# A change to a kernel

A Trainium2 kernel in raw Bass. Each change is traced through the code before it is run; then its result is given, and at the end why.

## The inputs

From the reference program:

~~~python
D_MODEL = 1024
BATCH = 1
SEQ = 512
DEPTH = 2
CHUNK = 64
Q_BLOCK = 128
HEAD_DIM = 64
N_HEADS_DIFF = 4
DIFF_V_DIM = 2 * HEAD_DIM
N_HEADS_SB = 8
N_HEADS_FOX = 8
W_DIFF = N_HEADS_DIFF * DIFF_V_DIM
W_SB = N_HEADS_SB * HEAD_DIM
W_FOX = N_HEADS_FOX * HEAD_DIM
D_MIX = W_DIFF + W_SB + W_FOX
ROT_DIM = HEAD_DIM // 4
ROPE_THETA = 500000.0
NORM_EPS = 1e-6
IN_SPLITS = [W_DIFF, W_DIFF, W_DIFF, W_DIFF,
             W_SB, W_SB, W_SB, W_SB,
             W_FOX, W_FOX, W_FOX, W_FOX,
             N_HEADS_FOX]
D_IN = sum(IN_SPLITS)
GRID_W = 64
CTX_LEN = 256
N_MIXERS = 4
EPS = 1e-6
NEG_INF = -1e30
F32 = jnp.float32
HY_ORDER = 2
HY_SHORT = 3
HY_EMB = 33
HY_FFN = 64
HY_FAST_DECAY = 0.3
HY_SLOW_DECAY = 1.5
HY_TARGET = 1e-2
HY_SHIFT = 0.05
SW_HQ = 16
SW_HKV = 4
SW_REP = SW_HQ // SW_HKV
SW_HD = 64
SW_WINDOW = 128
SW_BLOCK = SW_WINDOW
ROPE_BASE = 10000.0
GD_H = 8
GD_DK = 128
GD_DV = 128
GD_QK = GD_H * GD_DK
GD_V = GD_H * GD_DV
GD_CONV = 3
GD_CHUNK = 64
def setup_inputs(seed=0):
    out = dict(first_inputs(seed))
    for name, value in second_inputs(seed + 1).items():
        if name != "x":
            out[name + "_2"] = value
    return out
def setup_inputs(seed=0):
    import zlib
    import numpy as np
    out = dict(_drawn_inputs(seed))
    spreads = {}
    factors = {'diff_subln': 3.566,
     'ctx_2': 4.753,
     'ada_b_2': 3.944,
     'norm1_w_2': 8.0,
     'norm2_w_2': 39.707,
     'final_norm_w_2': 8.675,
     'hy_b_in_2': 7.938,
     'hy_short_b_2': 7.566,
     'hy_ffn_b1_2': 5.915,
     'hy_ffn_b2_2': 4.331,
     'hy_sin_freq_2': 8.0,
     'hy_b_out_2': 64.0,
     'sw_sink_2': 8.0}
    for name, (base, spread) in spreads.items():
        noise = np.random.default_rng([zlib.crc32(name.encode()), seed]).standard_normal(out[name].shape)
        drawn = base * np.exp(spread * noise) if base else spread * noise
        out[name] = jnp.asarray(drawn.astype(out[name].dtype))
    for name, factor in factors.items():
        out[name] = (out[name] * factor).astype(out[name].dtype)
    return out
~~~

## The kernel

This version passes the check below. Parts that the changes do not touch are left out, as marked.

~~~python
from contextlib import ExitStack
import math
import numpy as np
import concourse.bass as bass
from concourse import mybir
F32 = mybir.dt.float32
BF16 = mybir.dt.bfloat16
U32 = mybir.dt.uint32
ALU = mybir.AluOpType
ACT = mybir.ActivationFunctionType
AX_X = mybir.AxisListType.X
P = 128
D = 1024
KD = D // P
T = 512
TC = 256
DEPTH = 2
# ... lines 18 to 23 left out
TWO_PI = 2 * math.pi
WSLOTS = 6
# ... lines 26 to 36 left out
N_LV = _cols(LAYER_COLS, [("g_pre", KD), ("g_post", KD), ("subln", 1), ("lam_vec", 4), ("f_bias", 1),
                          ("lam_init", 1), ("one_minus", 1), ("ada_b", 48)])
N_GV = _cols(GLOBAL_COLS, [("norm1", 2 * KD), ("norm2", 2 * KD), ("final", KD),
# ... lines 40 to 53 left out
    two = lambda a: np.concatenate([a, a], axis=0)
# ... lines 55 to 62 left out
    for n, L in (("l", T), ("c", TC)):
        half = L // 2
# ... lines 65 to 78 left out
        tt = np.linspace(0.0, 1.0, L, dtype=np.float32)[:, None]
# ... lines 80 to 96 left out
    def take(self, n):
        a = self.at
        self.at += n
        return a
# ... lines 101 to 111 left out
        self.counts = {}
        self.last = None
        sems.phase = 0
    def mark(self, sem=None):
        sem = sem or f"{self.name}_step"
        self.counts[sem] = self.counts.get(sem, 0) + 1
        self.last = (self.sems[sem], self.counts[sem])
        return self.sems[sem]
def end_phase(A):
    if A.last:
        A.e.wait_ge(*A.last)
    if A.sems.phase:
        A.e.wait_ge(A.sems["cleared"], A.sems.phase)
    A.e.sem_inc(A.sems["arrived"], 1)
    A.sems.phase += 1
    A.e.wait_ge(A.sems["arrived"], 3 * A.sems.phase)
    A.counts = {}
    A.last = None
# ... lines 130 to 145 left out
def build(nc, a, out):
    with ExitStack() as ctx:
        S = Sems()
# ... lines 149 to 152 left out
        S["w_used"] = ctx.enter_context(nc.semaphore("w_used"))
# ... lines 154 to 168 left out
        ID_, ON_, GV_, LV_, LS_, MOD_ = (total.take(P), total.take(P), total.take(N_GV), total.take(N_LV),
# ... lines 170 to 172 left out
        AR_ = total.at
        AR_END = 57040
        M = ctx.enter_context(nc.sbuf_tensor("mem", [P, AR_END], F32))
        ps = ctx.enter_context(nc.psum_tensor("ps", [P, 8, 512], F32))
        def v(at, *dims, p=P, p0=0):
            n = int(np.prod(dims))
            x = M[p0:p0 + p, at:at + n]
            if len(dims) == 2:
                x = x.rearrange("p (a b) -> p a b", b=dims[1])
            if len(dims) == 3:
                x = x.rearrange("p (a b c) -> p a b c", b=dims[1], c=dims[2])
            return x
# ... lines 185 to 196 left out
        MISC = v(MISC_, 96)
# ... lines 198 to 200 left out
        def gv(name, i=0, n=1, p=P):
            at = GV_ + GLOBAL_COLS[name][0] + i
            return M[0:p, at:at + n]
# ... lines 204 to 212 left out
        mm = nc.tensor.matmul
        tr = nc.tensor.transpose
        act = nc.scalar.activation
        tt, ts, stt = nc.vector.tensor_tensor, nc.vector.tensor_scalar, nc.vector.scalar_tensor_tensor
# ... lines 217 to 235 left out
            def get(self, extra=0):
                s = self.get_half(extra)
                self.get_half(extra + 1)
                return s
            def next(self, halves=2):
                self.n += halves
            def done(self, pe, halves=2):
                self.e.wait_ge(*pe.last)
                self.e.sem_inc(S["w_used"], halves)
                self.n += halves
        N_HYB = 2 * (12 + 3)
        MOD_SLOTS = 24
        MOD_FIRST = 20
        H_PHASES = 3
# ... lines 250 to 252 left out
        BEFORE_FIRST = DEPTH * N_HYB + sum(HY_SLOTS)
        FIRST_RING = [(BEFORE_FIRST + i) % WSLOTS for i in range(WSLOTS)] + list(range(WSLOTS + 2, WSLOTS + 7)) + [LATE, WSLOTS + 1]
        FIRST_OPEN = PHASES_TO_SWA - 2
        PLACE = [n % 4 for n in range(DEPTH * N_HYB)] + [n % WSLOTS for n in range(DEPTH * N_HYB, BEFORE_FIRST)]
# ... lines 257 to 268 left out
        LANDED, FREED, seen = [], [], {}
# ... lines 270 to 313 left out
        def act_norm(A, src, sq, rs, n, bank, turn, loads=(), summed=False):
# ... lines 315 to 328 left out
        def pe_sums(bank, x, start, stop, at=0):
            groups = x.shape[-1] // P
            rows = P // groups
# ... lines 332 to 335 left out
        def pe_spread(A, rs, n, banks, at=0):
            rows = P // (n // P)
            for g, bank in enumerate(banks):
                m = mm(ps[:, bank, at:at + P], ONES[rows * g:rows * g + 1, :], rs[rows * g:rows * g + 1, 0:P],
                       start=True, stop=True)
            m.then_inc(A.mark("spread"), 1)
# ... lines 342 to 345 left out
        def pe_norm(A, sq, rs, n, bank, turn, banks=None):
            for k in range(KD):
                A.e.wait_ge(S["squares_v" if k % 2 else "squares"], (turn - 1) * 4 + k // 2 + 1)
                m = pe_sums(bank, sq[:, k, :], k == 0, k == KD - 1)
            m.then_inc(A.mark("stat"), 1)
            if banks:
                A.e.wait_ge(S["inverted"], turn)
                pe_spread(A, rs, n, banks)
# ... lines 354 to 366 left out
        RIGHT = [v(RIGHT_ + i * 1024, 4, 256) for i in range(4)]
        LEFT = [v(at, 4, P) for at in [HT_ + 4096 + i * 512 for i in range(4)] + [LEFT_, LEFT_ + 512]]
        WIDE_LEFT = [v(at, 4, 256) for at in (HT_ + 4096, HT_ + 5120, LEFT_)]
# ... lines 370 to 381 left out
        HK = [(kind, which, t) for kind in range(3) for which in "qkvg" for t in range(4)]
        SEVEN = [4 * c + t for c in (1, 3, 4, 5, 7, 8, 9, 11) for t in (0, 2)]
# ... lines 384 to 425 left out
        def quarter(s, t, i, j):
            return Wc[s][:, 4 * j:4 * j + 4, (t + i) * P:(t + i + 1) * P]
        def right(i, j):
            return HTL[:, 4 * i:4 * i + 4, 256 * j:256 * j + 256]
        def left(pair, i):
            return LEFT[(4 * pair + i) % 6]
        def pool_hyb_proj(A, l):
            gp = nc.gpsimd.tensor_tensor
# ... lines 434 to 444 left out
            for j in BLOCKS:
# ... lines 446 to 452 left out
                else:
                    pair = SEVEN.index(j)
                    x, places = [left(pair, i) for i in range(4)], [((4 * pair + i) % 6,) for i in range(4)]
                    w = lambda i, k: quarter(s, t, i, k)
                SUMS = ((w(1, 0), w(1, 1), ALU.add, 2), (x[0], w(0, 0), ALU.subtract, 1),
# ... lines 458 to 465 left out
        def pe_seven(A, l, j, s):
            first = 4 * BLOCKS.index(j)
            if j in SEVEN_V:
                SL = [WIDE_LEFT[i] for i in (1, 2, 0, 2)]
                w = lambda i, k: wide_quarter(s, i, k)
            else:
                SL = [left(SEVEN.index(j), i) for i in range(4)]
                w = lambda i, k: quarter(s, j % 4, i, k)
            PRODUCTS = ((w(0, 0), right(0, 0), 0), (SL[1], RIGHT[1], 2), (SL[0], RIGHT[0], 0), (SL[2], RIGHT[2], 3),
# ... lines 475 to 502 left out
        def act_seven_last(A, l, j):
            if HK[j][1] in "gq":
                fn, scale = {"g": (ACT.Silu, 1.0), "q": (ACT.Copy, 0.125)}[HK[j][1]]
# ... lines 506 to 508 left out
        def dve_seven(A, l, j):
            def add(out, unit, x, sem="product_read"):
                A.e.wait_ge(S["product"], PRODUCT_NO[unit])
                tt(out, seven(l, unit), x, ALU.add).then_inc(A.mark(sem), 1)
            for unit in products_of(j):
                _, i, u = unit
                C = corners(j, u)
# ... lines 516 to 761 left out
        HEADS = [(kind, pair) for kind in range(3) for pair in range(4)]
        UN = [(kind, pair, i) for kind, pair in HEADS for i in range(NQ)]
# ... lines 764 to 770 left out
        def pe_attn(A):
            for s in range(len(UN) + LAG):
                if s < len(UN):
                    kind, pair, i = UN[s]
# ... lines 775 to 788 left out
                if s >= LAG:
                    u = s - LAG
                    kind, pair, i = UN[u]
                    done = u - 1 if kind == 0 else u
# ... lines 793 to 805 left out
        def pe_pv(A, hh):
            kind, pair = HEADS[hh]
# ... lines 808 to 818 left out
        def act_attn(A):
            mxn = 0
            for s in range(len(UN) + LAG):
                if s >= LAG:
                    u = s - LAG
                    kind, pair, i = UN[u]
# ... lines 825 to 830 left out
                    src = ps[:, b:b + n, 0:(i + 1) * P].rearrange("p c (j q) -> p c j q", q=P)
                    act(dst, src, ACT.Copy).then_inc(A.mark("turned_out"), 1)
                if s < len(UN):
                    kind, pair, i = UN[s]
# ... lines 835 to 850 left out
        def dve_attn(A):
            def evac_o(hh):
                kind, pair = HEADS[hh]
# ... lines 854 to 862 left out
            for s in range(len(UN) + LAG + 1):
                if s < len(UN):
                    kind, pair, i = UN[s]
# ... lines 866 to 871 left out
                if 1 <= s <= len(UN):
                    u = s - 1
                    kind, pair, i = UN[u]
# ... lines 875 to 951 left out
        def pe_post_stat(A, k):
# ... lines 953 to 956 left out
            if k == KD - 1:
                m.then_inc(A.mark("stat"), 1)
# ... lines 959 to 962 left out
        def act_hyb_out(A, l):
            if l == DEPTH - 1:
                A.e.dma_start(CT, a["ctx"]).then_inc(S["const_in"], 16)
# ... lines 966 to 968 left out
            A.e.wait_ge(S["stat"], 1)
# ... lines 970 to 974 left out
            A.e.wait_ge(S["stat"], 2)
            act_root(A, RS[:, 0:P], ps[:, 0, 0:P], D)
            for k in range(KD):
                A.e.wait_ge(S["b_ready"], k + 1)
                act(SQ[:, k, :], XT[:, k, :], ACT.Square).then_inc(A.mark("squares"), 1)
                if l + 1 < DEPTH:
                    gain = LS_ + (l + 1) * N_LV + LAYER_COLS["g_pre"][0] + k
                    act(EARLY[:, k, :], XT[:, k, :], ACT.Copy, scale=M[:, gain:gain + 1]).then_inc(A.mark("f_ready"), 1)
            if l == DEPTH - 1:
                A.e.wait_ge(S["const_in"], 16)
            end_phase(A)
        def dve_hyb_out(A):
# ... lines 987 to 989 left out
            for h in range(4):
                q = blocks(QT[:, h, :])
                stt(q, q, SMALL[:, 8:9], spread(HEAD_BANKS, h * P), ALU.mult, ALU.mult).then_inc(A.mark(), 1)
                A.e.wait_ge(*A.last)
                tt(GT[:, h, :], GT[:, h, :], QT[:, h, :], ALU.mult).then_inc(A.mark("h_ready"), 1)
# ... lines 995 to 999 left out
            for k in range(KD):
                stt(blocks(YS[:, k, :]), blocks(YS[:, k, :]), lv("g_post", k), spread(POST_BANKS), ALU.mult, ALU.mult)\
                    .then_inc(A.mark(), 1)
                scaled = A.last
                if k:
                    tt(XT[:, k - 1, :], XT[:, k - 1, :], YS[:, k - 1, :], ALU.add).then_inc(A.mark("b_ready"), 1)
                A.e.wait_ge(*scaled)
            tt(XT[:, KD - 1, :], XT[:, KD - 1, :], YS[:, KD - 1, :], ALU.add).then_inc(A.mark("b_ready"), 1)
            end_phase(A)
        def side(n):
            return (T, XT, HTL) if n == 0 else (TC, CT, v(HT_ + KD * T, KD, TC))
        def act_mod_norm(A, n, sq, rs, layer, which, turn, bank=7, loads=(), summed=False):
            L, X, H = side(n)
            act_norm(A, X, sq, rs, L, bank, turn, loads, summed)
            for k in range(KD):
                A.e.wait_ge(S["scaled"], (turn - 1) * KD + k + 1)
                act(H[:, k, :], H[:, k, :], ACT.Identity, bias=mod(layer, which, k, n)).then_inc(A.mark("h_ready"), 1)
        def dve_mod_norm(A, n, sq, rs, layer, which, norm, turn, banks, summed=False):
            L, X, H = side(n)
            sc = v(MOD_ + layer * 96, 48, 2)[:, (which + 1) * KD:(which + 2) * KD, n]
            g = MISC[:, 40:48]
            if not summed:
                dve_squares(A, X, sq)
            stt(g, sc, 1.0, gv(norm, layer * KD, KD), ALU.add, ALU.mult).then_inc(A.mark(), 1)
            dve_invert(A, rs, turn)
            A.e.wait_ge(S["spread"], turn)
            for k in range(KD):
                stt(blocks(H[:, k, :]), blocks(X[:, k, :]), g[:, k:k + 1], spread(banks), ALU.mult, ALU.mult)\
                    .then_inc(A.mark("scaled"), 1)
            A.e.wait_ge(*A.last)
        ym = Map(AR_)
# ... lines 1031 to 1036 stand in the diff
        HEP, HEM, HOM, HOP = 2, 3, 1, 0
        FILTER_OF = (HEP, HEM, HOM, HOP)
        DATA_OF = (0, 1, 1, 0)
        class Hy:
            def __init__(s, n):
# ... lines 1042 to 1045 left out
                s.norm_banks = ((2, 3, 4, 5), (2, 3))[n]
                s.ne = L // P // 2
                s.U3_ = U3_ + 4096 * n
                s.U3 = v(s.U3_, 24, L)
                s.FWD = v(FWD_, 4, s.ne * s.H).rearrange("p a (t f) -> p a t f", f=s.H)
                s.INV = v(INV_, 4, s.ne * (s.H + 1)).rearrange("p a (f t) -> p a f t", t=s.H + 1)
                s.SIN_DC = v(INV_ + 2 * s.ne * (s.H + 1), s.H + 2)
                s.HE = v(HE_, 4, s.ne * 512).rearrange("p a (t n) -> p a t n", n=512)
                s.H2, s.HR = v(H2_, L + 1), v(HR_, L + 1)
                other = (HT_, HT_ + 2048)[n]
                s.KS = [v(KS_, 4 * s.ne, 512), v(other, 4 * s.ne, 512)]
# ... lines 1057 to 1063 stand in the diff
        CX_HE = [v(at, 4, 512) for at in (HE_, HE_ + 2048)]
        CX_FOLD = v(INV_ + 516, 8, TC // 2).rearrange("p (a b) t -> p a b t", a=2)
        OUT_TMP = [v(U3_ + 10240 + 512 * i, 512) for i in range(4)]
        W3_AT, FB_AT = (W3_, FWD_ + 512), (FB_, FWD_ + 1024)
        OUT_BIAS, OUT_BIAS_C = MISC[:, 48:56], MISC[:, 24:32]
        def window_slot(e, y, n, j):
            at = DEPTH * N_HYB + sum(HY_SLOTS[:y.n]) + 12 + n * y.ne + j
            e.wait_ge(S[f"w_in{PLACE[at]}"], LANDED[at])
            return v(SLOT_AT[PLACE[at]], 4, 512)
        def load_filter_out(e, sem, n, at=0):
            c, o = UNITS[n]
            for d in range(2):
                lo = o * 2048 + d * 1024 + c * 512
                e.dma_start(v(W3_AT[at], 512, p=64, p0=64 * d), a["hy_ffn_w3_2"][:, lo:lo + 512]).then_inc(sem, 16)
            e.dma_start(v(FB_AT[at], 512, p=1), a["hy_filter_bias_2"][o:o + 1, c * 512:(c + 1) * 512]).then_inc(sem, 16)
        def pe_filter(A, y, j, m, bank, at=0):
            r = 64 * (m % 2)
            lo = j * P
            h = (y.H2, y.H2, y.HR, y.HR)[m]
            lo += (0, 1, 1, 0)[m]
            mm(ps[:, bank, :], h[r:r + 64, lo:lo + P], v(W3_AT[at], 512, p=64, p0=r), start=True, stop=True)\
                .then_inc(A.mark("filter_full"), 1)
        def dve_filter(A, y, n, j, done, bank, biased=None):
            w = window_slot(A.e, y, n, j)
            for m in range(4):
                A.e.wait_ge(S["filter_full"], done + m + 1)
                tt(y.HE[:, m, j, :], ps[:, bank + m, :], w[:, m, :], ALU.mult).then_inc(A.mark("filter_used"), 1)
            if j == 0:
                A.e.wait_ge(*A.last)
                tt(y.HE[0:1, 0, 0, :], y.HE[0:1, 0, 0, :], FB, ALU.add).then_inc(A.mark(biased), 1)
        def dve_filter_fold(A, y, j, half):
            ra, rb, rc, rd = (y.HE[:, m, j, :] for m in range(4))
            x0, x1 = y.Q[:, 0, :], y.Q[:, 1, :]
            A.e.wait_ge(*A.last)
            if half == 0:
                tt(x0, ra, rb, ALU.add).then_inc(A.mark(), 1)
                tt(x1, ra, rb, ALU.subtract).then_inc(A.mark(), 1)
                A.e.wait_ge(*A.last)
                tt(ra, rc, rd, ALU.add).then_inc(A.mark(), 1)
                tt(rb, rc, rd, ALU.subtract).then_inc(A.mark(), 1)
            else:
                tt(rc, x0, ra, ALU.add).then_inc(A.mark(), 1)
                tt(rd, x0, ra, ALU.subtract).then_inc(A.mark(), 1)
# ... lines 1107 to 1119 stand in the diff
            for j in range(24):
                A.e.wait_ge(S["psum_full"], j + 1)
                if j >= 2:
                    A.e.wait_ge(S["dve_out"], j - 1)
                if j == 0:
                    A.e.wait_ge(S["d_ready"], 1)
                act(y.UT[j % 2][:, 1:L + 1], ps[:, j % 4, 0:L], ACT.Identity, bias=gv("hy_b_in", j)).then_inc(A.mark("act_out"), 1)
# ... lines 1127 to 1144 stand in the diff
                    s = st.get()
                if j >= 4:
                    A.e.wait_ge(S["act_out"], j - 3)
                for k in range(KD):
                    if j == 0:
                        A.e.wait_ge(S["h_ready"], k + 1)
                    m = mm(ps[:, j % 4, 0:L], Wc[s][:, k, (j % 4) * P:(j % 4 + 1) * P], H[:, k, :],
                           start=(k == 0), stop=(k == KD - 1))
                    if k == 0 and j % 4 == 0 and j:
                        m.then_inc(S["w_used"], 2)
                m.then_inc(A.mark("psum_full"), 1)
                if j == 0:
                    A.e.wait_ge(S["const_in"], 16 * 5)
                    mm(ps[0:64, 6, 0:L], v(FB_, 64, p=33), v(HR_, L, p=33), start=True, stop=True).then_inc(A.mark("e_ready"), 1)
                if j == 1:
                    A.e.wait_ge(S["c_ready"], 1)
                    mm(ps[:, 5, 0:L], v(FB_ + 64, P, p=64), v(H2_, L, p=64), start=True, stop=True).then_inc(A.mark("e_ready"), 1)
                for t in range(y.ne):
                    if j == FILTER_AT[t]:
                        if t == 0:
                            A.e.wait_ge(S["const_in"], 16 * 8)
                            A.e.wait_ge(S["i_ready"], 1)
                        for m in range(4):
                            if t:
                                A.e.wait_ge(S["filter_used"], m + 1)
                            pe_filter(A, y, t, m, 4 + m)
                if j == 23:
                    st.done(A)
                elif j % 4 == 3:
# ... lines 1174 to 1211 stand in the diff
            for j in range(24):
                u, o = y.UT[j % 2], y.U3[:, j, :]
                A.e.wait_ge(S["act_out"], j + 1)
                ts(o, u[:, 1:L + 1], gv("hy_sw", 24 + j), gv("hy_sb", j), ALU.mult, ALU.add).then_inc(A.mark(), 1)
                A.e.wait_ge(*A.last)
                stt(o, u[:, 0:L], gv("hy_sw", j), o, ALU.mult, ALU.add).then_inc(A.mark(), 1)
                A.e.wait_ge(*A.last)
                stt(o, u[:, 2:L + 2], gv("hy_sw", 48 + j), o, ALU.mult, ALU.add).then_inc(A.mark("dve_out"), 1)
                for t in range(y.ne):
                    if j == FILTER_AT[t] + 1:
                        dve_filter(A, y, 0, t, 4 * t, 4)
                        dve_filter_fold(A, y, t, 0)
                        dve_filter_fold(A, y, t, 1)
            end_phase(A)
        LAST = len(UNITS) - 1
        def pe_hy_b(A, y, st):
            ne = y.ne
            def spectrum(n):
                A.e.wait_ge(S["filter_folded"], ne * n)
                A.e.sem_inc(S["w_used"], ne)
# ... lines 1232 to 1242 left out
            def filters(n):
                A.e.wait_ge(S["filter_in"], 48 * n)
                for j in range(ne):
                    for m in range(4):
                        if j:
                            A.e.wait_ge(S["filter_used"], 4 * (ne * (n - 1) + j - 1) + m + 1)
                        else:
                            A.e.wait_ge(S["act_out"], 4 * ne * n - 3 + m)
                        pe_filter(A, y, j, m, m)
            def turn(n):
                A.e.wait_ge(S["data_folded"], n + 1)
                for j in range(2 * ne):
                    A.e.wait_ge(S["filter_used" if n < LAST else "act_out"], 4 * ne * (n + 1) - 3 + j)
# ... lines 1256 to 1258 left out
            def data(n):
                c, o = UNITS[n]
                A.e.wait_ge(S["turned_out"], 2 * ne * (n + 1))
                for i in range(2 * ne):
                    if n and i < 2:
                        A.e.wait_ge(S["o_out"], 4 * n - 1 + i)
                    if i >= 2:
                        A.e.wait_ge(S["product_read"], 2 * ne * n + i - 1)
# ... lines 1267 to 1272 left out
                    m.then_inc(A.mark("c_ready"), 1)
            def inverse(n):
                KS = y.KS[n % 2]
                for b in range(4):
# ... lines 1277 to 1279 left out
                    if b == 0:
                        A.e.wait_ge(S["product_read"], 2 * ne * (n + 1) - 1)
                    if b >= 2:
                        A.e.wait_ge(S["o_out"], 4 * n + b - 1)
                    for i in range(2 * ne):
# ... lines 1285 to 1288 left out
                        sine, lo, hi = (y.SIN_DC, 0, y.H + 2) if i == 0 else (y.INV[:, 2 + kind, g, 1:], 1, y.H + 1)
# ... lines 1290 to 1303 left out
        def act_hy_b(A, y):
            ne = y.ne
            load_filter_out(A.e, S["filter_in"], 1)
            for n in range(-1, LAST + 1):
                if n < LAST:
# ... lines 1309 to 1311 left out
                    for i in range(4 * ne):
                        A.e.wait_ge(S["psum_full"], 4 * ne * (n + 1) + i + 1)
                        act(KS[:, i, :], ps[:, i % 4, :], ACT.Copy,
                            scale=gv("dft_" + y.tag, 0 if i in (0, 2 * ne) else 1)).then_inc(A.mark("act_out"), 1)
# ... lines 1316 to 1396 left out
        def pe_ctx_b(A, st):
            H = CX.H
# ... lines 1399 to 1416 left out
                A.e.sem_inc(S["w_used"], 1)
# ... lines 1418 to 1481 left out
        def act_ctx_b(A):
            H = CX.H
# ... lines 1484 to 1523 left out
        def dve_ctx_b(A):
            L, H = CX.L, CX.H
# ... lines 1526 to 1613 left out
        def pool_ctx_b(A):
            gp = nc.gpsimd.tensor_tensor
# ... lines 1616 to 1629 left out
        one = Map(AR_)
# ... lines 1631 to 1642 left out
        class Moe:
# ... lines 1644 to 1701 left out
            def plan(s):
# ... lines 1703 to 1708 left out
                for e in range(N_EXP):
                    pair = e // 2
# ... lines 1711 to 1747 left out
        def dve_top(A, m_, n, row, turn, done, after_rounds=None, after_count=None):
# ... lines 1749 to 1791 left out
        def pe_gate_stat(A, m_, z, ks, ready):
            L, _, H = side(z)
            rows = P // (L // P)
# ... lines 1795 to 1832 left out
        def pe_gate_rows(A, z, groups, done):
            H = side(z)[2]
# ... lines 1835 to 1865 left out
        def dve_gate_gain(A, m_):
            for z in m_.sides:
                scale = v(MOD_ + 96 * m_.layer, 48, 2)[:, 4 * KD:5 * KD, z]
# ... lines 1869 to 1883 left out
            nc.vector.tensor_copy(RINV[z], turned[:, :, 0]).then_inc(A.mark("e_ready"), 1)
# ... lines 1885 to 2207 left out
        def act_second_gate(A, m_):
            H = side(0)[2]
# ... lines 2210 to 2293 left out
        def act_aux(A, m_, spot):
            for n in m_.spots.get(spot, ()):
# ... lines 2296 to 2300 left out
                if kind == "x" and m_.ctx:
                    u, half = j // 2, j % 2
# ... lines 2303 to 2307 left out
                elif kind == "x":
                    for d in range(2):
                        ins = act(m_.XS[i % 2][:, 2 * j + d, :, 0:CAP_L],
                                  ps[:, bank, m_.wide * d:m_.wide * (d + 1)].rearrange("p (e s) -> p e s", s=CAP_L), ACT.Identity,
                                  bias=m_.shift(2 * j + d, 0))
                        ins.then_inc(A.mark("aux_act" if d else None), 1)
                elif kind == "xc":
                    for d in range(2):
                        ins = act(m_.XS[i % 2][:, 2 * j + d, :, CAP_L:],
                                  ps[:, bank, P * d:P * d + P].rearrange("p (e s) -> p e s", s=CAP_C), ACT.Identity,
                                  bias=m_.shift(2 * j + d, 1))
# ... lines 2319 to 2321 left out
        def dve_aux(A, m_, spot):
            for n in m_.spots.get(spot, ()):
# ... lines 2324 to 2332 left out
                elif kind == "i":
                    copy = nc.vector.tensor_copy
                    for u in range(2):
                        for r in range(2):
                            e, at = 4 * i + 2 * u + r, 18 * u
                            rows = ps[64 * r:64 * r + 64, bank, :]
# ... lines 2339 to 2463 left out
                    A.e.sem_inc(S["w_used"], 2)
# ... lines 2465 to 2529 left out
        def dve_moe_d(A, m_):
# ... lines 2531 to 2535 left out
            def product(e):
# ... lines 2537 to 2547 left out
            def scale(group):
# ... lines 2549 to 2621 left out
        def act_sw_a(A):
            e = A.e
            loads = ((v(AX_, 1024), a["k_axial"]), (v(OS_, 512), a["k_masks"]))
# ... lines 2625 to 2651 left out
        def pe_sw_a(A, st):
            pe_norm(A, SQW(T), v(RT2_, T), T, 7, 1, SW_BANKS[0])
            for j, (w, n, t) in enumerate(SWT):
                L, _, H = side(n)
# ... lines 2656 to 2703 left out
        def act_sw_rope(A, r):
            src = r if r < 8 else 8 + (r - 8) // 2
# ... lines 2706 to 2807 left out
        def act_sw_c(A):
            for s in range(len(SU) + SLAG):
# ... lines 2810 to 2822 left out
                if s < len(SU):
# ... lines 2824 to 2831 left out
                    for c in range(2):
                        act(PW[s % 4][:, c, 0:wd], score_cols(s, c, 0, wd), ACT.Exp,
                            bias=MISC[:, 32 + at + c:33 + at + c], accum_out=MISC[:, 40 + at + c:41 + at + c]).then_inc(A.mark(), 1)
                    act(MISC[:, 48 + at:50 + at], MISC[:, 48 + at:50 + at], ACT.Exp).then_inc(A.mark("probs"), 1)
            end_phase(A)
        def dve_sw_c(A):
            def evac_o(w):
                A.e.wait_ge(S["o_full"], w + 1)
                for h in range(2):
                    g, i, _ = SU[4 * w + 2 * h]
                    src = turn_bank(("out", w, 0))[64 * h:64 * h + 64].rearrange("p (a b q) -> p a b q", a=2, b=2)
# ... lines 2843 to 2877 left out
        def pe_final(A):
# ... lines 2879 to 2882 left out
            A.e.wait_ge(S["inverted"], 1)
            pe_spread(A, FINAL_RS, T, GATE_SPREAD, P)
        def act_final(A, m_):
# ... lines 2886 to 2889 left out
            A.e.wait_ge(S["stat"], 1)
# ... lines 2891 to 2900 left out
        def dve_final(A):
            dve_invert(A, FINAL_RS, 1)
            A.e.wait_ge(S["spread"], 1)
            for k in range(KD):
                stt(blocks(HTL[:, k, :]), blocks(XT[:, k, :]), gv("final", k), spread(GATE_SPREAD, P), ALU.mult, ALU.mult)\
                    .then_inc(A.mark("scaled"), 1)
            A.e.wait_ge(*A.last)
        MOES = [Moe(0), Moe(1)]
        @block.sync
        def _(sp):
# ... lines 2911 to 2916 left out
            for l in range(DEPTH):
                wi, wo = (a[n][bass.ds(l, 1)] for n in ("w_in", "w_out"))
                def project(c):
                    for half in range(2):
                        st.load(wi[:, 2 * c + half].rearrange("o p n -> (o p) n"))
# ... lines 2922 to 2927 left out
                for c in range(1, 12):
                    project(c)
                    for slot in range(DEPTH * MOD_SLOTS):
# ... lines 2931 to 2934 left out
            for y in HYENAS:
# ... lines 2936 to 2951 left out
        def _(e):
            A = Engine(e, "pe", S)
            st = Stream(e)
            pe_setup(A)
            for l in range(DEPTH):
# ... lines 2957 to 2965 stand in the diff
            pe_sw_a(A, st)
            pe_sw_c(A)
            pe_second_gate(A, MOES[1], st)
            pe_moe_d(A, MOES[1], st)
            pe_final(A)
        @block.scalar
        def _(e):
            A = Engine(e, "act", S)
            act_setup(A)
            for l in range(DEPTH):
# ... lines 2976 to 2984 stand in the diff
            act_sw_a(A)
            act_sw_c(A)
            act_second_gate(A, MOES[1])
            act_moe_d(A, MOES[1])
            act_final(A, MOES[1])
        @block.vector
        def _(e):
            A = Engine(e, "dve", S)
            dve_setup(A)
            for l in range(DEPTH):
# ... lines 2995 to 3003 stand in the diff
            dve_sw_a(A)
            dve_sw_c(A)
            dve_second_gate(A, MOES[1])
            dve_moe_d(A, MOES[1])
            dve_final(A)
        @block.gpsimd
        def _(e):
            A = Engine(e, "pool", S)
# ... lines 3012 to 3017 stand in the diff
                    pool_first_gate(A)
                if p == PHASES_TO_SWA - 1:
                    pool_experts(A, MOES[0])
                clear_last_phase(A)
def pack_vectors(inp):
# ... lines 3023 to 3030 left out
    for l in range(DEPTH):
# ... lines 3032 to 3042 left out
    g = {
        "norm1": np.concatenate([col(inp["norm1_w_2"][l]) for l in range(2)], axis=1),
        "norm2": np.concatenate([col(inp["norm2_w_2"][l]) for l in range(2)], axis=1),
        "final": col(inp["final_norm_w_2"]), "hy_b_in": col(inp["hy_b_in_2"]),
        "hy_sw": np.concatenate([col(inp["hy_short_w_2"][i]) for i in range(3)], axis=1),
        "hy_sb": col(inp["hy_short_b_2"]), "hy_b_out": col(inp["hy_b_out_2"]),
        "ffn_b1": short(f(inp["hy_ffn_b1_2"])[:, None]), "ffn_b2": short(np.tile(f(inp["hy_ffn_b2_2"]), 2)[:, None]),
        "freq": short(np.tile(f(inp["hy_sin_freq_2"]).T, (2, 1))), "sink": np.broadcast_to(f(inp["sw_sink_2"])[None], (P, 16)),
# ... lines 3051 to 3055 left out
WEIGHTS = ["hy_ffn_w1_2", "hy_ffn_w2_2", "hy_ffn_w3_2", "hy_filter_bias_2"]
# ... lines 3057 to 3067 left out
def expert_slots(gate, up, down, halves_first):
# ... lines 3069 to 3071 left out
    pairs = ((g, u, 0, 0), (g, u, 1, 1), (d, d, 0, 1)) if halves_first else ((g, g, 0, 1), (u, u, 0, 1), (d, d, 0, 1))
    for at, (x, y, cx, cy) in enumerate(pairs):
        for half in range(2):
            to = 4 * half + 2 * at if halves_first and at < 2 else 4 * at + 2 * half
            out[:, to], out[:, to + 1] = x[cx, half], y[cy, half]
# ... lines 3077 to 3079 left out
def prepare(inputs):
# ... lines 3081 to 3083 left out
    w_in = f("w_in")
# ... lines 3085 to 3096 left out
    arrays["hy_ffn_w2_2"] = np.tile(f("hy_ffn_w2_2"), (1, 2))
# ... lines 3098 to 3114 left out
~~~

## The check

Each version is built for the chip and then run in the instruction-level simulator with its race detector on. The run must end, and the outputs must be finite and agree with the reference within bounds. A version can fail by a data race, a semaphore race, a deadlock, NaN or inf, wrong values, a read of memory that it has not written, or a refusal by the build. The simulator fills memory that was never written with NaN and refuses most reads of bytes that still belong to an earlier tile.

## Change 1, to the kernel above

~~~diff
--- before.py
+++ after.py
@@ -1031,6 +1031,7 @@
         U3_, FWD_, INV_ = ym.take(24 * 512), ym.take(4 * 2 * 256), ym.take(4 * 2 * 257)
         KS_, HE_, H2_, HR_ = ym.take(4096), ym.take(4096), ym.take(513), ym.take(513)
         W3_, FB_ = ym.take(512), ym.take(512)
+        YR_, YL_, YB_ = ym.take(3 * 1024), ym.take(3 * 512), ym.take(48)
         assert ym.at <= AR_END, ym.at
         FB = v(FB_, 512, p=1)
         UNITS = [(0, 0), (1, 0), (0, 1), (1, 1)]
@@ -1057,7 +1058,7 @@
                 s.Q_ = (HT_ + KD * T, HT_)[n]
                 s.Q = v(s.Q_, 4, 512)
                 s.FOLD = v(s.Q_, 8, s.H).rearrange("p (a b) t -> p a b t", a=2)
-                s.UT = [v(KS_ + i * 516, L + 2) for i in range(2)]
+                s.UT = [v(KS_ + i * 516, L + 2) for i in range(2 if n else 4)]
             def natural(s, c):
                 return v(s.U3_ + 4 * c * s.L, 2 * s.ne, 512)
         HYENAS = [Hy(0), Hy(1)]
@@ -1107,13 +1108,14 @@
                 A.e.wait_ge(*A.last)
                 tt(ra, x1, rb, ALU.add).then_inc(A.mark(), 1)
                 tt(rb, x1, rb, ALU.subtract).then_inc(A.mark("filter_folded"), 1)
-        def act_hy_a(A, y):
+        def hy_loads(y):
+            return [(v(FWD_, 4 * y.ne * y.H), a[f"k_fwd_{y.tag}"]), (v(INV_, 4 * y.ne * (y.H + 1)), a[f"k_inv_{y.tag}"]),
+                     (v(HR_, y.L, p=33), a[f"k_pos_{y.tag}"]), (v(FB_, 64, p=33), a["hy_ffn_w1_2"]),
+                     (v(FB_ + 64, P, p=64), a["hy_ffn_w2_2"])]
+        def act_hy_ctx(A, y):
             e = A.e
             L = y.L
-            pairs = [(v(FWD_, 4 * y.ne * y.H), a[f"k_fwd_{y.tag}"]), (v(INV_, 4 * y.ne * (y.H + 1)), a[f"k_inv_{y.tag}"]),
-                     (v(HR_, L, p=33), a[f"k_pos_{y.tag}"]), (v(FB_, 64, p=33), a["hy_ffn_w1_2"]),
-                     (v(FB_ + 64, P, p=64), a["hy_ffn_w2_2"])]
-            act_mod_norm(A, y.n, v(KS_, KD, L), v(y.Q_, L), 0, 0, 1, loads=pairs, summed=not y.n)
+            act_mod_norm(A, y.n, v(KS_, KD, L), v(y.Q_, L), 0, 0, 1, loads=hy_loads(y))
             for r in range(2):
                 A.e.wait_ge(S["b_ready"], r + 1)
                 act(v(H2_, L, p=(64, P)[r]), v(y.Q_, L, p=(64, P)[r]), ACT.Sin).then_inc(A.mark("c_ready"), 1)
@@ -1127,18 +1129,13 @@
                 if j == 3:
                     A.e.wait_ge(S["e_ready"], 2)
                     load_filter_out(e, S["const_in"], 0)
-                    if y.n:
-                        e.wait_ge(S["const_in"], 16 * 8)
-                        load_filter_out(e, S["const_in"], 1, 1)
-            A.e.wait_ge(S["const_in"], 16 * (11 if y.n else 8))
-            end_phase(A)
-        def pe_hy_a(A, y, st):
+                    e.wait_ge(S["const_in"], 16 * 8)
+                    load_filter_out(e, S["const_in"], 1, 1)
+            A.e.wait_ge(S["const_in"], 16 * 11)
+            end_phase(A)
+        def pe_hy_ctx(A, y, st):
             L = y.L
-            if y.n:
-                pe_norm(A, v(KS_, KD, L), v(y.Q_, L), L, 7, 1, y.norm_banks)
-            else:
-                A.e.wait_ge(S["inverted"], 1)
-                pe_spread(A, v(y.Q_, L), L, y.norm_banks)
+            pe_norm(A, v(KS_, KD, L), v(y.Q_, L), L, 7, 1, y.norm_banks)
             _, _, H = side(y.n)
             for j in range(24):
                 if j % 4 == 0:
@@ -1174,38 +1171,213 @@
                     st.next()
             end_phase(A)
         FILTER_AT = (17, 19)
+        FILTER_BLOCK = (8, 9)
         MAGIC = 1.5 * 2.0 ** 23
         PI2_HI = 6.28125
         PI2_LO = TWO_PI - PI2_HI
         PI_IN = 3.1415925
-        def dve_hy_a(A, y):
+        def dve_angle(A, y, r):
             L = y.L
-            dve_mod_norm(A, y.n, v(KS_, KD, L), v(y.Q_, L), 0, 0, "norm1", 1, y.norm_banks, summed=not y.n)
-            if y.n:
-                for z, out_bias in enumerate((OUT_BIAS, OUT_BIAS_C)):
-                    tt(out_bias, gv("hy_b_out", 0, KD), v(MOD_, 48, 2)[:, 2 * KD:3 * KD, z], ALU.mult).then_inc(A.mark(), 1)
+            A.e.wait_ge(S["e_ready"], r + 1)
+            rows = (64, P)[r]
+            x, n = v(y.Q_, L, p=rows), v(y.Q_ + 512, L, p=rows)
+            src = ps[0:rows, 6 - r, 0:L]
+            ts(x, src, gv("ffn_b1" if r == 0 else "ffn_b2", p=rows), gv("freq", r, p=rows), ALU.add, ALU.mult).then_inc(A.mark(), 1)
+            A.e.wait_ge(*A.last)
+            ts(n, x, 1 / TWO_PI, MAGIC, ALU.mult, ALU.add).then_inc(A.mark(), 1)
+            A.e.wait_ge(*A.last)
+            ts(n, n, -MAGIC, None, ALU.add).then_inc(A.mark(), 1)
+            A.e.wait_ge(*A.last)
+            stt(x, n, -PI2_HI, x, ALU.mult, ALU.add).then_inc(A.mark(), 1)
+            A.e.wait_ge(*A.last)
+            stt(x, n, -PI2_LO, x, ALU.mult, ALU.add).then_inc(A.mark(), 1)
+            A.e.wait_ge(*A.last)
+            ts(x, x, PI_IN, -PI_IN, ALU.min, ALU.max).then_inc(A.mark("b_ready"), 1)
+        def hy_tile(j):
+            return HYENAS[0].UT[j % 4]
+        def hy_left(b, i):
+            return v((KS_ + 2064, KS_ + 2576, KS_ + 3088, YL_, YL_ + 512, YL_ + 1024)[(4 * b + i) % 6], 4, P)
+        HY_RIGHT = [v(YR_, 4, 256), v(YR_ + 1024, 4, 256), right(0, 1), v(YR_ + 2048, 4, 256)]
+        HY_BLOCKS = 12
+        NO_BIAS, TAP_BIAS = v(YB_, 24), v(YB_ + 24, 24)
+        def hy_product(b, i):
+            n = 7 * b + i
+            return ps[:, n % 4, 256 * (n // 4 % 2):256 * (n // 4 % 2) + 256]
+        def hy_corner(b, i, k):
+            return hy_tile(2 * b + i)[:, 1 + 256 * k:257 + 256 * k]
+        def pool_hy_lat(A):
+            gp = nc.gpsimd.tensor_tensor
+            A.last, A.counts = None, {}
+            for b in range(HY_BLOCKS):
+                n = DEPTH * N_HYB + b // 2 * 2
+                for half in range(2):
+                    A.e.wait_ge(S[f"w_in{PLACE[n + half]}"], LANDED[n + half])
+                w = lambda i, k: quarter(PLACE[n], 2 * b % 4, i, k)
+                x = [hy_left(b, i) for i in range(4)]
+                SUMS = ((w(1, 0), w(1, 1), ALU.add), (x[0], w(0, 0), ALU.subtract),
+                        (w(0, 0), w(1, 0), ALU.subtract), (w(0, 1), x[1], ALU.subtract))
+                for i, (one, two, op) in enumerate(SUMS):
+                    if 4 * b + i >= 6:
+                        b_, i_ = divmod(4 * b + i - 6, 4)
+                        A.e.wait_ge(S["product"], 7 * b_ + (2, 1, 3, 5)[i_] + 1)
+                    if A.last:
+                        A.e.wait_ge(*A.last)
+                    gp(x[i], one, two, op).then_inc(A.mark("weights"), 1)
+        def pe_hy_lat(A, st):
+            y = HYENAS[0]
+            A.e.wait_ge(S["inverted"], 1)
+            pe_spread(A, v(y.Q_, T), T, y.norm_banks)
+            for b in range(HY_BLOCKS):
+                if b % 2 == 0:
+                    s = st.get()
+                w = lambda i, k: quarter(s, 2 * b % 4, i, k)
+                SL, R = [hy_left(b, i) for i in range(4)], HY_RIGHT
+                PRODUCTS = ((w(0, 0), right(0, 0), 0, 0), (SL[1], R[1], 2, 2), (SL[0], R[0], 0, 0), (SL[2], R[2], 3, 3),
+                            (w(0, 1), right(1, 0), 0, 0), (SL[3], right(1, 1), 4, 0), (w(1, 1), R[3], 0, 4))
+                for i, (one, two, lefts, rights) in enumerate(PRODUCTS):
+                    if 7 * b + i >= 8:
+                        b_, i_ = divmod(7 * b + i - 8, 7)
+                        A.e.wait_ge(*((S["product_read"], 6 * b_ + i_) if i_ else (S["copied"], b_ + 1)))
+                    if lefts:
+                        A.e.wait_ge(S["weights"], 4 * b + lefts)
+                    if rights and b == 0:
+                        A.e.wait_ge(S["data_folded"], rights)
+                    for k in range(4):
+                        if b == 0 and i == 0:
+                            A.e.wait_ge(S["h_ready"], k + 1)
+                        m = mm(hy_product(b, i), one[:, k, :], two[:, k, :], start=(k == 0), stop=(k == 3))
+                        if b and b % 2 == 0 and i == 0 and k == 0:
+                            m.then_inc(S["w_used"], 2)
+                    m.then_inc(A.mark("product"), 1)
+                    if (b, i) == (0, 3):
+                        A.e.wait_ge(S["const_in"], 16 * 5)
+                        mm(ps[0:64, 6, 0:T], v(FB_, 64, p=33), v(HR_, T, p=33), start=True, stop=True).then_inc(A.mark("e_ready"), 1)
+                    if (b, i) == (1, 2):
+                        A.e.wait_ge(S["c_ready"], 1)
+                        mm(ps[:, 5, 0:T], v(FB_ + 64, P, p=64), v(H2_, T, p=64), start=True, stop=True).then_inc(A.mark("e_ready"), 1)
+                for t in range(y.ne):
+                    if b == FILTER_BLOCK[t]:
+                        if t == 0:
+                            A.e.wait_ge(S["const_in"], 16 * 8)
+                            A.e.wait_ge(S["i_ready"], 1)
+                        for m_ in range(4):
+                            if t:
+                                A.e.wait_ge(S["filter_used"], m_ + 1)
+                            pe_filter(A, y, t, m_, 4 + m_)
+                if b == HY_BLOCKS - 1:
+                    st.done(A)
+                elif b % 2:
+                    st.next()
+            end_phase(A)
+        def act_hy_lat(A):
+            y = HYENAS[0]
+            def sine(r):
+                A.e.wait_ge(S["b_ready"], r + 1)
+                act(v(H2_, T, p=(64, P)[r]), v(y.Q_, T, p=(64, P)[r]), ACT.Sin).then_inc(A.mark("c_ready"), 1)
+            def first_product(b):
+                A.e.wait_ge(S["product"], 7 * b + 1)
+                if b >= 2:
+                    A.e.wait_ge(S["dve_out"], 2 * (b - 1))
+                act(hy_corner(b, 0, 0), hy_product(b, 0), ACT.Copy).then_inc(A.mark("copied"), 1)
+            def middle_tap(b):
+                A.e.wait_ge(S["j_ready"], b + 1)
+                for j in (2 * b, 2 * b + 1):
+                    act(y.U3[:, j, :], hy_tile(j)[:, 1:T + 1], ACT.Identity, bias=TAP_BIAS[:, j:j + 1], scale=gv("hy_sw", 24 + j))\
+                        .then_inc(A.mark("k_ready"), 1)
+            act_mod_norm(A, 0, v(KS_, KD, T), v(y.Q_, T), 0, 0, 1, loads=hy_loads(y), summed=True)
+            first_product(0)
+            sine(0)
+            first_product(1)
+            sine(1)
+            A.e.wait_ge(S["e_ready"], 2)
+            load_filter_out(A.e, S["const_in"], 0)
+            middle_tap(0)
+            for b in range(2, HY_BLOCKS):
+                first_product(b)
+                middle_tap(b - 1)
+            middle_tap(HY_BLOCKS - 1)
+            A.e.wait_ge(S["const_in"], 16 * 8)
+            end_phase(A)
+        def dve_hy_lat(A):
+            y = HYENAS[0]
+            def right_sums():
+                r00, r01, r10, r11 = right(0, 0), right(0, 1), right(1, 0), right(1, 1)
+                R = HY_RIGHT
+                A.e.wait_ge(S["h_ready"], KD)
+                for out, one, two in ((R[0], r01, r00), (R[1], r11, R[0]), (R[2], r11, r01), (R[3], r10, R[1])):
+                    tt(out, one, two, ALU.subtract).then_inc(A.mark("data_folded"), 1)
+                    A.e.wait_ge(*A.last)
+            def biases():
+                taps = [gv("hy_sw", 24 * i, 24) for i in range(3)]
+                ts(NO_BIAS, gv("hy_b_in", 0, 24), -1.0, None, ALU.mult).then_inc(A.mark(), 1)
+                tt(TAP_BIAS, taps[0], taps[1], ALU.add).then_inc(A.mark(), 1)
+                A.e.wait_ge(*A.last)
+                tt(TAP_BIAS, TAP_BIAS, taps[2], ALU.add).then_inc(A.mark(), 1)
+                A.e.wait_ge(*A.last)
+                tt(TAP_BIAS, TAP_BIAS, gv("hy_b_in", 0, 24), ALU.mult).then_inc(A.mark(), 1)
+                A.e.wait_ge(*A.last)
+                tt(TAP_BIAS, TAP_BIAS, gv("hy_sb", 0, 24), ALU.add).then_inc(A.mark(), 1)
+                A.e.wait_ge(*A.last)
+            def outer_taps(b):
+                for j in (2 * b, 2 * b + 1):
+                    u, o = hy_tile(j), y.U3[:, j, :]
+                    A.e.wait_ge(S["k_ready"], j + 1)
+                    stt(o, u[:, 0:T], gv("hy_sw", j), o, ALU.mult, ALU.add).then_inc(A.mark(), 1)
+                    A.e.wait_ge(*A.last)
+                    stt(o, u[:, 2:T + 2], gv("hy_sw", 48 + j), o, ALU.mult, ALU.add).then_inc(A.mark("dve_out"), 1)
+            def joined(b):
+                C = lambda i, k: hy_corner(b, i, k)
+                def add(i, out, x, sem="product_read"):
+                    A.e.wait_ge(S["product"], 7 * b + i + 1)
+                    tt(out, hy_product(b, i), x, ALU.add).then_inc(A.mark(sem), 1)
+                for j in (2 * b, 2 * b + 1):
+                    nc.vector.tensor_copy(hy_tile(j)[:, 0:T + 2:T + 1], NO_BIAS[:, j:j + 1].to_broadcast([P, 2])).then_inc(A.mark(), 1)
+                A.e.wait_ge(S["copied"], b + 1)
+                add(1, C(1, 0), C(0, 0))
+                A.e.wait_ge(*A.last)
+                add(2, C(0, 1), C(1, 0))
+                A.e.wait_ge(*A.last)
+                add(3, C(1, 1), C(0, 1), None)
+                add(3, C(1, 0), C(1, 0))
+                if b:
+                    outer_taps(b - 1)
+                add(4, C(0, 0), C(0, 0))
+                add(5, C(0, 1), C(0, 1))
+                A.e.wait_ge(*A.last)
+                add(6, C(1, 0), C(1, 0))
+                A.e.wait_ge(*A.last)
+                A.e.sem_inc(S["j_ready"], 1)
+            dve_mod_norm(A, 0, v(KS_, KD, T), v(y.Q_, T), 0, 0, "norm1", 1, y.norm_banks, summed=True)
+            biases()
+            right_sums()
+            dve_angle(A, y, 0)
+            joined(0)
+            dve_angle(A, y, 1)
+            A.e.wait_ge(S["c_ready"], 2)
+            nc.vector.memset(y.H2[:, T:T + 1], 0.0).then_inc(A.mark(), 1)
+            A.e.wait_ge(*A.last)
+            nc.vector.tensor_copy(y.HR, y.H2[:, ::-1]).then_inc(A.mark("i_ready"), 1)
+            for b in range(1, HY_BLOCKS):
+                joined(b)
+                for t in range(y.ne):
+                    if b == FILTER_BLOCK[t] + 1:
+                        dve_filter(A, y, 0, t, 4 * t, 4)
+                        dve_filter_fold(A, y, t, 0)
+                        dve_filter_fold(A, y, t, 1)
+            outer_taps(HY_BLOCKS - 1)
+            end_phase(A)
+        def dve_hy_ctx(A, y):
+            L = y.L
+            dve_mod_norm(A, y.n, v(KS_, KD, L), v(y.Q_, L), 0, 0, "norm1", 1, y.norm_banks)
+            for z, out_bias in enumerate((OUT_BIAS, OUT_BIAS_C)):
+                tt(out_bias, gv("hy_b_out", 0, KD), v(MOD_, 48, 2)[:, 2 * KD:3 * KD, z], ALU.mult).then_inc(A.mark(), 1)
             for r in range(2):
-                A.e.wait_ge(S["e_ready"], r + 1)
-                rows = (64, P)[r]
-                x, n = v(y.Q_, L, p=rows), v(y.Q_ + 512, L, p=rows)
-                src = ps[0:rows, 6 - r, 0:L]
-                ts(x, src, gv("ffn_b1" if r == 0 else "ffn_b2", p=rows), gv("freq", r, p=rows), ALU.add, ALU.mult).then_inc(A.mark(), 1)
-                A.e.wait_ge(*A.last)
-                ts(n, x, 1 / TWO_PI, MAGIC, ALU.mult, ALU.add).then_inc(A.mark(), 1)
-                A.e.wait_ge(*A.last)
-                ts(n, n, -MAGIC, None, ALU.add).then_inc(A.mark(), 1)
-                A.e.wait_ge(*A.last)
-                stt(x, n, -PI2_HI, x, ALU.mult, ALU.add).then_inc(A.mark(), 1)
-                A.e.wait_ge(*A.last)
-                stt(x, n, -PI2_LO, x, ALU.mult, ALU.add).then_inc(A.mark(), 1)
-                A.e.wait_ge(*A.last)
-                ts(x, x, PI_IN, -PI_IN, ALU.min, ALU.max).then_inc(A.mark("b_ready"), 1)
+                dve_angle(A, y, r)
                 A.e.wait_ge(S["c_ready"], r + 1)
             nc.vector.memset(y.H2[:, L:L + 1], 0.0).then_inc(A.mark(), 1)
             A.e.wait_ge(*A.last)
             nc.vector.tensor_copy(y.HR, y.H2[:, ::-1]).then_inc(A.mark("i_ready"), 1)
-            if y.n:
-                A.e.wait_ge(S["stat"], 1)
+            A.e.wait_ge(S["stat"], 1)
             for u in y.UT:
                 nc.vector.memset(u[:, 0:1], 0.0).then_inc(A.mark(), 1)
                 nc.vector.memset(u[:, L + 1:L + 2], 0.0).then_inc(A.mark("d_ready" if u is y.UT[1] else None), 1)
@@ -2957,9 +3129,9 @@
                 pe_hyb_proj(A, st, l)
                 pe_attn(A)
                 pe_hyb_out(A, st, l)
-            pe_hy_a(A, HYENAS[0], st)
+            pe_hy_lat(A, st)
             pe_hy_b(A, HYENAS[0], st)
-            pe_hy_a(A, HYENAS[1], st)
+            pe_hy_ctx(A, HYENAS[1], st)
             pe_ctx_b(A, st)
             pe_first_gate(A, MOES[0], st)
             pe_moe_both(A, MOES[0], st)
@@ -2976,9 +3148,9 @@
                 act_hyb_proj(A, l)
                 act_attn(A)
                 act_hyb_out(A, l)
-            act_hy_a(A, HYENAS[0])
+            act_hy_lat(A)
             act_hy_b(A, HYENAS[0])
-            act_hy_a(A, HYENAS[1])
+            act_hy_ctx(A, HYENAS[1])
             act_ctx_b(A)
             act_first_gate(A, MOES[0])
             act_moe_d(A, MOES[0])
@@ -2995,9 +3167,9 @@
                 dve_hyb_proj(A, l)
                 dve_attn(A)
                 dve_hyb_out(A)
-            dve_hy_a(A, HYENAS[0])
+            dve_hy_lat(A)
             dve_hy_b(A, HYENAS[0])
-            dve_hy_a(A, HYENAS[1])
+            dve_hy_ctx(A, HYENAS[1])
             dve_ctx_b(A)
             dve_first_gate(A, MOES[0])
             dve_moe_d(A, MOES[0])
@@ -3012,6 +3184,8 @@
             for p in range(PHASES_TO_SWA + 3):
                 if p in (1, 1 + H_PHASES):
                     pool_hyb_proj(A, p // H_PHASES)
+                if p == 1 + DEPTH * H_PHASES:
+                    pool_hy_lat(A)
                 if p == PHASES_TO_SWA - 3:
                     pool_ctx_b(A)
                 if p == PHASES_TO_SWA - 2:
~~~

### Trace

1. Hunks in order.
- `ym.take` adds `YR_`, `YL_` and `YB_`: 3072, 1536 and 48 floats.
- `s.UT` holds four tiles for `n == 0`, at `KS_ + i * 516`.
- `hy_loads` is split out, and `act_hy_a`, `pe_hy_a` become context-only.
- `dve_angle` is split out.
- New `pool_hy_lat`, `pe_hy_lat`, `act_hy_lat`, `dve_hy_lat` compute seven products per block in half banks of PSUM banks 0 to 3. They use `product`, `product_read`, `copied`, `weights`, `data_folded`, `j_ready`, `k_ready`, `dve_out`.
- `dve_hy_ctx` keeps the old path.
- The engine programs call the new functions, with Pool at `p == 1 + DEPTH * H_PHASES`.

2. Space and names. The `ym` map grows from 26634 to 31290 floats, so `AR_` must be at most 25750. The lines that set `AR_` and declare the semaphore names are left out. Tiles end at `KS_ + 1548 + 514 = KS_ + 2062`. The three `hy_left` slots in `KS_` run from `KS_ + 2064` to `KS_ + 3600`, inside the 4096, and the other three fill `YL_`. Nothing overlaps.

3. Pool's phase. `pool_hyb_proj` runs at p = 1 and 4, with three phases a layer, so p = 7 follows the two layers and matches `pe_hy_lat`. Pool's operands are all SBUF. For b = 0, n = 30 and `PLACE[30] = 0`, and both halves are awaited on `w_in`.

4. Arithmetic. The left sums are x0 = w10 + w11, x1 = x0 − w00, x2 = w00 − w10, x3 = w01 − x1. The right sums are R0 = r01 − r00, R1 = r11 − R0, R2 = r11 − r01, R3 = r10 − R1. The corners end as C00 = p0 + p4, C01 = p0 + p1 + p2 + p5, C11 = p0 + p1 + p2 + p3, C10 = p0 + p1 + p3 + p6. This is the Winograd form, with R3 carrying the minus sign. R2 overwrites `right(0, 1)` after R0 has read it, with `A.e.wait_ge(*A.last)` between them, and no product uses the old r01. The pads hold −bias, which cancels the bias folded into `TAP_BIAS` at both edges. `biases()` writes both vectors before `joined(0)`, and `middle_tap` reads `TAP_BIAS` behind `j_ready`.

5. Left ring of six. Is a slot overwritten while PE reads it? Sum 6 (b = 1, i = 2) reuses SL[0] of block 0, which product 2 reads, and waits `product >= 3`. Sum 9 reuses SL[3], read by product 5, and waits 6. Sum 47 gives b_ = 10, i_ = 1 and waits 72, which is product (10, 1). The tuple `(2, 1, 3, 5)` matches `PRODUCTS`. `w_used` rises on the first matmul of an even block. The Trainium skill's "TensorE: Matmul & The Clock Gate" states that matmuls complete in program order. Product 5 of the previous block waited for `weights >= 4 * b + 4` of that block, so Pool's weight reads are over too.

6. Reuse of the same PSUM bytes. Product n lands in bank `n % 4`, at columns `256 * (n // 4 % 2)`. The bytes repeat at n + 8. n = 8 waits `copied >= 1`, n = 9 waits `product_read >= 1`, and n = 83 gives (10, 5) and waits 65. Each block marks `product_read` six times, because the first `add(3, ...)` passes `None`. The counts agree. Banks 2 and 3 also hold the norm spread, and product 1 waits `data_folded >= 2`, which follows `h_ready >= KD`, so those reads are finished.

7. Sharing of a bank. Is the reader of product n ordered against the write of product n + 4 in the other half of the same bank?
- `first_product(0)` reads `ps[:, 0, 0:256]` on ScalarE after `product >= 1`. It comes behind `act_mod_norm`.
- Product 4 writes `ps[:, 0, 256:512]`. Its entry is `(w(0, 1), right(1, 0), 0, 0)`, and `7 * b + i >= 8` is false, so it has no wait of its own.
- PE's earlier waits in this phase are `inverted >= 1`, `w_in` for both halves, `h_ready`, `weights >= 3`, `data_folded >= 3` and `const_in >= 80`. `h_ready >= KD` covers ScalarE only up to the instruction before the copy. None of these passes through `copied`.
- VectorE reads product 1 in bank 1 inside `joined(0)`, behind `dve_angle(A, y, 0)`. Product 5 writes bank 1's upper half after `weights >= 4` only.
- In the middle, n = 40 writes bank 0's lower half after the read of n = 32, while n = 36 in the upper half may be under `add(1, ...)` of block 5.
- At the end, n = 83 shares bank 3 with n = 79 in the same way.

The Trainium skill's "PSUM — Partial Sum Buffer" states that two engines on one bank and quadrant collide even at disjoint columns, and that guards must go by bank. All of these accesses cover 128 partitions. The replaced loop used a whole bank per j and waited `act_out >= j - 3`, and that guard is gone. The printed waits look back eight products where the bank repeats after four, so the pair is unordered.

8. Written-bits. Each product opens with `start=(k == 0)` and closes its four matmuls before the next begins. A later start clears bits but leaves data, so finished sums survive.

9. SBUF tiles. `first_product(b)` waits `dve_out >= 2 * (b - 1)`, the outer taps of block b − 2, which themselves waited `k_ready`. For b = 11 that is 20. One neighbour pair on VectorE stands out at b = 0. `add(3, C(1, 1), C(0, 1), None)` reads C01 and `add(5, C(0, 1), C(0, 1))` rewrites it, with only `product` waits between, since `outer_taps` is skipped. The Trainium skill does not say whether this write-after-read on one engine is safe. If flagged, it is a data race as well.

10. Progress.
- PE at (1, 2) needs `c_ready >= 1`, which comes from `sine(0)`, `b_ready >= 1` and `e_ready >= 1` issued at (0, 3).
- `joined(1)` needs `middle_tap(0)`, which follows `sine(1)` and `dve_angle(A, y, 1)`, both earlier.
- `joined(b)` needs `middle_tap(b - 1)` behind `first_product(b)`, which needs `product >= 7 * b + 1` and the taps run in `joined(b - 1)`.
- PE after block 9 waits `filter_used`, given by VectorE after `joined(9)`.
- `const_in` reaches 80 and then 128.

Every wait is met. The second `dve_angle` rewrites `y.Q_` after `e_ready >= 2`, which follows the first sine through PE. The filters write banks 5 and 6 after `i_ready`. The context path keeps its waits.

11. Forecast. The arithmetic, the counts and the progress hold. The missing order of step 7 exists on every schedule and is first met in block 0, where product 4 writes bank 0 with no order against ScalarE's copy of product 0. The pair in step 9 ranks below it and belongs to the same class. A space or name refusal rests on lines left out. The run should stop on a PSUM bank conflict, and a pass would need the detector to judge half banks separately.

Verdict before the run: it fails with a data race (chance of passing: 27 in 100).

### Result

The version failed with a data race.

~~~text
PsumBankConflict: PSUM bank conflict (core 0): PE WRITE(ps) and the earlier Activation READ(ps) both use PSUM bank 0, partitions 0-31, and nothing orders them: the earlier instruction is Activation instruction #505 and engine PE is only synchronized with Activation instructions through #504.
Prior Instruction I-13124 : ACT Activation wait:S[product_b]>=1 out=[dt.float32@mem_set+41985:[[57040, 128], [1, 256]]] in=[dt.float32@ps_set:[[4096, 128], [1, 256]], 0, 1, 0] func=ActivationFunctionType.Copy  update:S[copied_b]++1
Current Instruction I-4881 :  PE Matmult out=[dt.float32@ps_set+256:[[4096, 128], [1, 256]]] in=[dt.float32@mem_set+8192:[[57040, 128], [1, 256]], dt.float32@mem_set+14336:[[57040, 128], [1, 128]]] start_tensor_calc=True stop_tensor_calc=False tile_size=(128, 128) tile_position=(0, 0) 
~~~

## Trying a fix

Step 7 found it: Activation #505, waiting product_b >= 1, is `first_product(0)` reading bank 0; the PE Matmult at ps+256 is product 4, with PE synchronized only through #504. The guard must look back four products, the bank's period, at every product, so one changed lookback covers both readers.

~~~diff
--- before.py
+++ after.py
@@ -1236,6 +1236,6 @@
                             (w(0, 1), right(1, 0), 0, 0), (SL[3], right(1, 1), 4, 0), (w(1, 1), R[3], 0, 4))
                 for i, (one, two, lefts, rights) in enumerate(PRODUCTS):
-                    if 7 * b + i >= 8:
-                        b_, i_ = divmod(7 * b + i - 8, 7)
+                    if 7 * b + i >= 4:
+                        b_, i_ = divmod(7 * b + i - 4, 7)
                         A.e.wait_ge(*((S["product_read"], 6 * b_ + i_) if i_ else (S["copied"], b_ + 1)))
                     if lefts:
~~~

Product 4 now waits `copied >= 1`, product 5 waits `product_read >= 1`, and product 83 waits `product_read >= 69`. Every bank is written only after its previous product was read, whichever half it used. The tighter waits could deadlock, but product 5 needs `joined(0)`, whose `dve_angle` needs only the `e_ready` issued after product 3, and later blocks progress likewise. A second fault hidden in left-out lines or in the new vector code is the larger risk. Chance of passing: 80 in 100.

The patched version passed the check.

The pass confirms that a lookback of four orders each bank's previous reader before its next write, and that no wait deadlocks. It cures the fault and gives up PE's lead of up to eight products; the half banks stay but buy no depth. The forecast's "product 83 waits `product_read >= 69`" is false: 79 is (11, 2), so the count is 68. The patched version was not run on a chip.

## Why change 1 failed

The deciding rule is from the Trainium skill's "PSUM — Partial Sum Buffer": two engines on one bank and quadrant collide even at disjoint columns. Before the change each j had a whole bank, and the wait on `act_out` looked back four, the same distance at which `j % 4` repeats. A chip is harmed where the accesses overlap in time (not run): that page gives status 1004 and wrong data for the reader.

The trace in hindsight. Step 7 decided it and holds. Step 3 is false in part.

Step 2 rested on left-out lines; the version built, so space and names held. Step 3 miscounted the offset: `N_HYB = 2 * (12 + 3)` is 30, so `DEPTH * N_HYB` is 60 and n = 60 for b = 0. By the printed line `PLACE[60]` is 60 % 6 = 0, while `PLACE[30]` is 30 % 4 = 2. The slip did not touch the verdict. Step 9's pair, `add(3, C(1, 1), C(0, 1), None)` against `add(5, C(0, 1), C(0, 1))` at b = 0, stands unchanged in the patched version, which passed, so the check does not count it as a race; the chip is not run.

To carry over. When a change packs two matmul outputs into halves of one PSUM bank, compare the period at which the bank index repeats with the distance the reuse wait looks back. The wait has to cover the other engines' last reader of the bank in the quadrants written, not only of the same columns.
